# A change to a kernel

A Trainium2 kernel in raw Bass. Each change is traced through the code before it is run; then its result is given, and at the end why.

## The inputs

From the reference program:

~~~python
D_MODEL = 2048
BATCH = 1
SEQ = 256
DEPTH = 1
POOL_WIDTH = 1024
POOL_GROUPS = 4
POOL_WINDOWS = (2, 4, 8, 16)
POOL_GROUP_DIM = POOL_WIDTH // POOL_GROUPS
CONF_WIDTH = 1024
CONF_KERNEL = 31
SCONV_WIDTH = 1024
SCONV_KERNEL = 3
N_BRANCH = 3
OFF_POOL = POOL_WIDTH
OFF_CONF = OFF_POOL + 2 * CONF_WIDTH
OFF_SCONV = OFF_CONF + 3 * SCONV_WIDTH
D_IN = OFF_SCONV + N_BRANCH * D_MODEL
D_FF = 5504
FFN_KERNEL = 3
EPS = 1e-6
DEPTH_2 = 2
GRID_W = 64
CTX_LEN = 256
HD = 64
H_A = 8
D_A = H_A * HD
H_B = 12
HKV_B = 4
D_B = H_B * HD
KV_B = HKV_B * HD
H_C = 6
NOPE_C = 128
ROPE_DIM = 64
QK_C = NOPE_C + ROPE_DIM
V_C = 128
D_C = H_C * V_C
Q_LORA = 768
KV_LORA = 512
D_MIX = D_A + D_B + D_C
N_IN = 3 * D_A + D_B + 2 * KV_B + Q_LORA + KV_LORA + ROPE_DIM + D_MIX
NA_ROWS = 8
NA_COLS = 16
SW_WINDOW = 128
SW_BLOCK = 128
Q_BLOCK = 128
ROPE_BASE = 10000.0
ADA_SCALE = 0.5
NEG_INF = -1e30
_drawn_inputs = setup_inputs
def setup_inputs(seed=0):
    out = dict(first_inputs(seed))
    for name, value in second_inputs(seed + 1).items():
        if name != "x":
            out[name + "_2"] = value
    return out
def setup_inputs(seed=0):
    import zlib
    import numpy as np
    out = dict(_drawn_inputs(seed))
    spreads = {}
    factors = {'gate_b': 8.0,
     'pool_scale': 2.673,
     'conf_conv_b': 4.894,
     'conf_ln_g': 3.374,
     'conf_ln_b': 8.0,
     'ctx_2': 3.242,
     'norm_w_2': 8.0,
     'b_ada_2': 8.0,
     'qn_a_2': 8.0,
     'kn_a_2': 8.0,
     'rpb_a_2': 8.0,
     'qn_b_2': 8.0,
     'kn_b_2': 8.0,
     'sink_b_2': 8.0,
     'qa_norm_2': 8.0,
     'kva_norm_2': 8.0,
     'w_qb_2': 4.386,
     'qn_c_2': 8.0,
     'kn_c_2': 8.0}
    for name, (base, spread) in spreads.items():
        noise = np.random.default_rng([zlib.crc32(name.encode()), seed]).standard_normal(out[name].shape)
        drawn = base * np.exp(spread * noise) if base else spread * noise
        out[name] = __import__('jax').numpy.asarray(drawn.astype(out[name].dtype))
    for name, factor in factors.items():
        out[name] = (out[name] * factor).astype(out[name].dtype)
    return out
~~~

## The kernel

This version passes the check below. Parts that the changes do not touch are left out, as marked.

~~~python
from contextlib import ExitStack
import numpy as np
import concourse.bass as bass
from concourse import mybir
F32 = mybir.dt.float32
F32R = mybir.dt.float32r
ALU = mybir.AluOpType
ACT = mybir.ActivationFunctionType
AX_X = mybir.AxisListType.X
P = 128
D = 2048
S = 256
KD = D // P
EPS = 1e-6
SLOTS = 8
HI_SLOTS = 4
QW = 8 * P
BANKS = 4
S_BANK, T_BANK, O_BANK = 2, 4, 6
BIASES = 2
LATE = 3
AHEAD = 3
BR = 1024
KB = BR // P
POOL_CONV = 6
POOL_WINDOWS = (2, 4, 8, 16)
PADW = 16
CONF_K = 31
SCONV_K = 3
D_FF = 5504
FF_CH = D_FF // P
FF_GROUP = 8
FF_GROUPS = FF_CH // FF_GROUP
FF_REST = FF_CH - FF_GROUPS * FF_GROUP
FF_K = 3
LAYERS = 2
HD = 64
H_A, H_B, HKV_B, H_C = 8, 12, 4, 6
QK_C = 192
NOPE = 128
Q_LORA, KV_LORA = 768, 512
SW_WINDOW = 128
GRID_W = 64
NA_ROWS, NA_COLS = 8, 16
# ... lines 45 to 51 stand in the diff
    for t, (nq, m) in list(enumerate(zip(quarters, mods), 0)):
        if t == 0 and before:
            for _ in range(before):
                out[0]["pre"].append((pos, a))
                if a % 8 == 7:
                    for lag, what in enumerate(("rows", "fold", "add")):
                        out[lag][what].append(a // 8)
                pos, a = pos + 1, a + 1
        out[t].update(pos=pos, cpos=cpos, nq=nq)
        pos += nq
        cpos += nq
        for _ in range(m):
            out[t]["mods"].append((pos, a))
            if a % 8 == 7:
                for lag, what in enumerate(("rows", "fold", "add")):
                    out[min(t + 1 + lag, n - 1)][what].append(a // 8)
            pos, a = pos + 1, a + 1
    assert a % 8 == 0
    return out
FFN_WEAVE = weave([2] * 2 * FF_GROUP + [1] * KD, MOD_FFN)
REST_WEAVE = weave([2] * 2 * FF_REST + [1] * KD, [0] * (2 * FF_REST + KD))
Z_SPLIT = [(2, 6, 8), (4, 5, 7)]
Z_BEFORE = 8
MOD_OUT = [0] + [2] * 12 + [0] * 3
Z_WEAVE = [weave([2] * Z_SPLIT[0][0], [0] * KD), weave([2] * Z_SPLIT[1][0], [0] * KD, Z_BEFORE)]
OUT_WEAVE = weave([2] * KD, MOD_OUT)
FFN_BLOCKS = sum(MOD_FFN) // 8
FFN_Q = 3 * KD + sum(MOD_FFN)
Z_MODS = [0, Z_BEFORE]
OUT_BLOCK = FF_GROUPS * FFN_BLOCKS
Z_BLOCK = OUT_BLOCK + sum(MOD_OUT) // 8
assert Z_BLOCK + Z_BEFORE // 8 == ADA_BLOCKS
PHASES = [("conf", 32, 16), ("sconv", 48, 24), ("pool", 16, 8), ("mix", 2, 8),
          ("br_c", 48, 32), ("br_a", 48, 32), ("br_b", 48, 32), ("wo", 32, 16),
          ("ffn_rest", 4 * FF_REST + 16, 2 * FF_REST + 16), ("ffn", FFN_Q * FF_GROUPS, 32 * FF_GROUPS)]
for _l in range(LAYERS):
    _n = Z_SPLIT[_l]
    PHASES += [(f"z{_l}", 2 * _n[0] + Z_MODS[_l], _n[0]), (f"a{_l}", 24, 12), (f"za{_l}", 2 * _n[1], _n[1]),
               (f"b{_l}", 20, 10), (f"zb{_l}", 2 * _n[2], _n[2]), (f"c{_l}", 22, 11), (f"kvb{_l}", 12, 12),
               (f"qb{_l}", 9, 9), (f"out{_l}", 32 + (0 if _l else sum(MOD_OUT)), 16)]
Q0, T0 = {}, {}
_q = _t = 0
for _name, _nq, _nt in PHASES:
    Q0[_name], T0[_name] = _q, _t
    _q, _t = _q + _nq, _t + _nt
NQ = _q
def _banks():
    banks, free, last = [], [], {}
    for name, _, nt in PHASES:
        for t in range(nt):
            ts = len(banks)
            b = ts % 2 if name[:2] in ("za", "zb") else ts % BANKS
            banks.append(b)
# ... lines 105 to 113 left out
def _converted():
    of = []
    for name, nq, _ in PHASES:
        own = set()
        if name == "ffn":
            own = {FFN_Q * g + pos for g in range(FF_GROUPS) for e in FFN_WEAVE for pos, _ in e["mods"]}
        elif name in ("z0", "z1"):
            l = int(name[1])
            own = {pos for e in Z_WEAVE[l] for pos, _ in e["pre"] + e["mods"]}
        elif name == "out0":
            own = {pos for e in OUT_WEAVE for pos, _ in e["mods"]}
# ... lines 125 to 128 left out
C0 = {name: next(c for c, s in enumerate(SQ) if s >= Q0[name]) for name, _, _ in PHASES}
FFN_C = 3 * KD
FF_LOOP = 3
def used(s, d):
    return P * CHUNKS.get(s, 8) if isinstance(d, int) and d == 0 else QW
# ... lines 134 to 155 left out
STAGE = {name: n + 1 for n, name in enumerate(STAGES)}
def repeat(eng, count, body, peel=0):
    n = count - peel
    if n > 1:
        with eng.Fori(0, n) as i:
            body(i)
    elif n == 1:
        body(0)
    for i in range(n, count):
        body(i)
def pick(t, j, a, b):
    if isinstance(j, int):
        return t[:, j, a:b]
    return t[:, bass.ds(j, 1), a:b].rearrange("p o c -> p (o c)")
def build(nc, stream, xT, ctxT, params, consts, natten, out):
# ... lines 171 to 174 left out
    def region(name, size):
        at[name] = top[0]
        top[0] += (size + 31) // 32 * 32
        assert top[0] <= nc.sbuf_usable_end, (name, top[0], nc.sbuf_usable_end)
    def sb(name, shape, dt, where, off=0):
        return nc.alloc_sbuf_tensor_at(name, [P] + list(shape), dt, offset=at[where] + off)
    region("raw", SLOTS * QW * 4)
# ... lines 182 to 189 left out
    raw = sb("raw", [SLOTS, QW], F32, "raw")
    wlo = sb("wlo", [SLOTS, QW], F32R, "raw")
    whi = sb("whi", [HI_SLOTS, QW], F32R, "whi")
    X = sb("X", [KD, 2 * S], F32, "x")
# ... lines 194 to 237 left out
    def pv(name, i, n=1):
        if isinstance(i, int):
# ... lines 240 to 244 left out
    with ExitStack() as ctx:
        psum = ctx.enter_context(nc.psum_tensor("psum", [P, 8, 512], F32))
        def sem(name):
            return ctx.enter_context(nc.semaphore(name))
        raw_in = [sem(f"raw_in{i}") for i in range(SLOTS)]
        hi_ready = sem("hi_ready")
        lo_ready = sem("lo_ready")
        weights_used = sem("weights_used")
        psum_free = sem("psum_free")
        params_in = sem("params_in")
        x_in = sem("x_in")
        ctx_in = sem("ctx_in")
        vector_stage = sem("vector_stage")
        sq_ready = sem("sq_ready")
        sq_used = sem("sq_used")
        stat_ready = sem("stat_ready")
        sqrt_ready = sem("sqrt_ready")
        cat_tmp = sem("cat_tmp")
        cat_hi = sem("cat_hi")
        cat_lo = sem("cat_lo")
        sig_ready = sem("sig_ready")
        sig_used = sem("sig_used")
        gate_ready = sem("gate_ready")
        piece_ready = sem("piece_ready")
        piece_hi = sem("piece_hi")
        piece_lo = sem("piece_lo")
        conv_pool = sem("conv_pool")
        conv_ready = sem("conv_ready")
        mean_ready = sem("mean_ready")
        ln_ready = sem("ln_ready")
        ln_act = sem("ln_act")
        acc_hi = sem("acc_hi")
        c_sig = sem("c_sig")
        rows_ready = sem("rows_ready")
        fold_ready = sem("fold_ready")
        rope_in = sem("rope_in")
        rot_ready = sem("rot_ready")
        rot_used = sem("rot_used")
        vt_ready = sem("vt_ready")
        vt_used = sem("vt_used")
        s_ready = sem("s_ready")
        max_ready = sem("max_ready")
        exp_ready = sem("exp_ready")
        probs_ready = sem("probs_ready")
        t_ready = sem("t_ready")
        pt_ready = sem("pt_ready")
        o_ready = sem("o_ready")
        o_used = sem("o_used")
        bias_in = [sem(f"bias_in{i}") for i in range(BIASES)]
        csq_ready = sem("csq_ready")
        csq_used = sem("csq_used")
        col_used = sem("col_used")
        mean_sq_ready = sem("mean_sq_ready")
        root_ready = sem("root_ready")
        rk_ready = sem("rk_ready")
        spread_ready = sem("spread_ready")
        spread_used = sem("spread_used")
# ... lines 302 to 308 stand in the diff
        rsq_used = sem("rsq_used")
        norm2_hi = sem("norm2_hi")
        norm2_lo = sem("norm2_lo")
        scaled_ready = sem("scaled_ready")
        h_hi = sem("h_hi")
        h_lo = sem("h_lo")
        ones = cv("ones")
        halves = cv("halves")
        jobs = []
        src_no = cat_no = pair_no = 0
        def job(name, srcs, n, width, scale=(), cat=(), after=None, roped=False, eps=EPS, at_=None, pairs=None):
            nonlocal src_no, cat_no, pair_no
            jobs.append(dict(name=name, srcs=srcs, n=n, width=width, scale=scale, cat=cat, after=after,
                             roped=roped, no=len(jobs), src0=src_no, cat0=cat_no, eps=eps, at=at_, pairs=pairs,
                             pair0=pair_no))
            src_no += len(srcs)
            cat_no += len(cat)
            pair_no += KD // 2 if pairs else 0
        def whole(ap):
            return (ap, ones, 0, P)
        def xjob(name, gname, goff, after, cat):
            srcs = [whole(X[:, k, 0:S]) for k in range(KD)]
            if cat:
                pieces = [(X[:, k, 0:S], [(0, S, pv(gname, goff + k), None)], hcat, k) for k in range(KD)]
                job(name, srcs, D, S, cat=pieces, after=after)
            else:
                job(name, srcs, D, S, scale=[(X[:, k, 0:S], pv(gname, goff + k), 0, P) for k in range(KD)],
                    after=after)
        JOBS_OF = {}
        def group(name, fill):
            a = len(jobs)
            fill()
            JOBS_OF[name] = range(a, len(jobs))
        def rst_of(j, p0=0, p1=P):
            w = jobs[j]["width"]
            if jobs[j]["at"]:
                return jobs[j]["at"][1][p0:p1]
            return cq_rst[p0:p1, 0:w] if jobs[j]["name"] == "cq" else rst[p0:p1, j % 2, 0:w]
        def sum_of(j):
            if jobs[j]["at"]:
                c = jobs[j]["at"][0]
                return psum[:, 7, c:c + S]
            return psum[:, 4 + j % 2, 0:jobs[j]["width"]]
        def running(name, acc, c, dst, pairs=None, eps=EPS):
            job(name, [whole(acc)], D, S, eps=eps, at_=(c, dst), pairs=pairs)
        group("norm1", lambda: xjob("norm1", "norm1_g", 0, None, True))
        group("ln", lambda: job("ln", [whole(conv[:, k, :]) for k in range(KB)], BR, S, after="centered"))
        group("norm2", lambda: running("norm2", racc[:, 0, 0:S], 0, rst[:, 0, 0:S]))
        group("hc0", lambda: running("hc0", racc[:, 0, S:2 * S], S, rst[:, 0, S:2 * S], (0, 1)))
        group("hx0", lambda: running("hx0", racc[:, 1, 0:S], 0, rst[:, 1, 0:S], (0, 0), EPS * EPS))
        group("final", lambda: running("final", racc[:, 1, S:2 * S], S, fin_rst[:, :]))
        def chunks_w(l):
            return 2 * S if l == 0 else S
# ... lines 362 to 400 left out
        def projections(name, l):
# ... lines 402 to 405 left out
            def heads_at(js, tile0):
                for n, j in enumerate(js):
                    t = tile0 + n
                    at_(t + 2, "sum", j, 0, 1)
# ... lines 410 to 413 left out
            if name in "ab":
# ... lines 415 to 419 left out
                for n, v in enumerate(VTS_OF[f"{name}{l}"]):
                    at_(nt - nv_ + n + 2, "vt", v, nt - nv_ + n)
            else:
# ... lines 423 to 431 left out
                at_(5, "sum", ckv, 0, 4)
# ... lines 433 to 436 left out
                at_(10, "sum", cq, 0, 3)
                at_(k0, "sq", cq, 3, 6, 10)
                at_(k0 + 1, "sum", cq, 3, 6)
# ... lines 440 to 453 left out
                for n, v in enumerate(VTS_OF[f"c{l}"]):
# ... lines 455 to 462 left out
            order = ("sum", "fin", "kpe", "rope", "vt", "cat", "col", "kfin", "spread", "qfin", "sq", "csq")
# ... lines 464 to 485 left out
        YCAT = [(0, 4), (4, 8), (8, 10), (10, 12), (12, 14), (14, 16)]
# ... lines 487 to 491 left out
        def pair_of(l, kind, c, qt):
            q0 = P * qt
            ctx_q = qt >= 2
            k0, nk = (S, S) if ctx_q else (0, 2 * S)
            u = dict(no=len(pairs), kind=kind, c=c, nk=nk, k0=k0, q0=q0, bias=None, swa=None, sink=None,
                     scale=(QK_C if kind == "c" else HD) ** -0.5)
            halves_ = [slice(HD * a, HD * a + HD) for a in range(2)]
            if kind == "a":
                u.update(qk=[[(qkv[r, c, q0:q0 + P], qkv[r, 4 + c, k0:k0 + nk]) for r in halves_]], v=[P * c, P * c + HD],
                         nv=HD, y=X[:, c, q0:q0 + P])
# ... lines 502 to 504 left out
            elif kind == "b":
                t = c // 3
                u.update(qk=[[(qkv[r, c, q0:q0 + P], qkv[r, 6 + t, k0:k0 + nk]) for r in halves_]], v=[P * t, P * t + HD],
                         nv=HD, y=X[:, 4 + c, q0:q0 + P], sink=H_B * l + B_ORDER[2 * c])
                assert B_ORDER[2 * c + 1] == B_ORDER[2 * c] + 3
                if not ctx_q:
                    u["swa"] = qt
            else:
                u.update(qk=[[(cqk[:, 2 * c + a, q0:q0 + P], cqk[:, KN + 2 * c + a, k0:k0 + nk]) for a in range(2)],
                             [(cqk[r, QROPE + c, q0:q0 + P], cqk[r, KR + c, k0:k0 + nk]) for r in halves_]],
                         v=[P * (2 * c), P * (2 * c + 1)], nv=P, y=X[:, 10 + 2 * c:12 + 2 * c, q0:q0 + P])
# ... lines 516 to 526 left out
        def beside(kind, l):
            n, slots = len(PAIRS_OF[f"{kind}{l}"]), 4 * Z_SPLIT[l]["ab".index(kind) + 1]
            at = {2 + p * (slots - 3) // (n + 1): p for p in range(n + 2)}
            assert len(at) == n + 2 and max(at) < slots
            z0 = sum(Z_SPLIT[l][:"ab".index(kind) + 1])
            for s, p in at.items():
                assert p < 2 or pairs[PAIRS_OF[f"{kind}{l}"][p - 2]]["c"] + (0 if kind == "a" else 4) < z0 + (s - 2) // 4
# ... lines 534 to 542 left out
        def _(sp):
            sp.dma_start(par[:, :], params).then_inc(params_in, 16)
            sp.dma_start(X[:, :, 0:S], xT).then_inc(x_in, 16)
            sp.dma_start(con[:, :], consts[:, 0:CO["invcount"]]).then_inc(params_in, 16)
            sp.dma_start(invcount[:, :], consts[:, CO["invcount"]:]).then_inc(params_in, 16)
            def load(n0, i):
                for k in range(SLOTS):
                    n = n0 + SLOTS * i + k
                    sp.wait_ge(weights_used, n + 1)
                    src = stream[n] if isinstance(n, int) else \
                        stream[bass.ds(n, 1)].rearrange("a p c -> p (a c)")
                    sp.dma_start(raw[:, k, :], src).then_inc(raw_in[k], 16)
            n = 0
            while n < NQ:
                turns = 0
                while n % SLOTS == 0 and n + SLOTS * (turns + 1) <= NQ and \
                        not any(n + SLOTS * turns + k in CHUNKS for k in range(SLOTS)):
                    turns += 1
                if turns:
                    repeat(sp, turns, lambda i: load(n, i))
                    n += SLOTS * turns
                else:
                    sp.wait_ge(weights_used, n + 1)
                    w = used(n, 0)
                    sp.dma_start(raw[:, n % SLOTS, 0:w], stream[n][:, 0:w]).then_inc(raw_in[n % SLOTS], 16)
                    n += 1
            done = [(0, 4), (4, 8), (8, 12), (12, 15), (15, 16)]
            for a, b in done:
                sp.wait_ge(x_tile, XT["out1"] + b)
                sp.dma_start(out[:, a:b, :], X[:, a:b, 0:S]).then_inc(out_done, 16)
            sp.wait_ge(out_done, 16 * len(done))
        @block.scalar
        def _(act):
            def hi(c, d=0):
                if isinstance(d, int) and c + d >= NC:
                    return
                s = SQ[c]
                slot = s % SLOTS
                act.wait_ge(raw_in[slot], 16 * (s // SLOTS + 1) + 16 // SLOTS * d)
                act.wait_ge(weights_used, (SQ[c - HI_SLOTS] + SLOTS if c >= HI_SLOTS else HI_SLOTS + c) + d + 1)
                n = used(s, d)
                act.activation(whi[:, c % HI_SLOTS, 0:n], raw[:, slot, 0:n], ACT.Copy).then_inc(hi_ready, 1)
            def plain(name, nq, step, peel=0):
# ... lines 586 to 588 left out
                repeat(act, nq // step, body, peel)
            def squares(j, a, b):
                J = jobs[j]
                for m in range(a, b):
                    ap, _, p0, p1 = J["srcs"][m]
# ... lines 594 to 601 left out
            def cat_hi_part(J, m):
                _, parts, cat, k = J["cat"][m]
                n = J["cat0"] + m
                act.wait_ge(cat_tmp, n + 1)
                for a, b, _, shift in parts:
# ... lines 607 to 611 left out
            def run_job(j):
                J = jobs[j]
# ... lines 614 to 622 left out
            def of_tile(func, dst, bank, s, d, no, nb, bias=0.0, width=S):
                act.wait_ge(weights_used, s + d + SLOTS + 1)
# ... lines 625 to 627 left out
            def square(no, ring, d, srcs, scales):
                for m, (ap, scale) in enumerate(zip(srcs, scales)):
# ... lines 630 to 654 left out
            repeat(act, 4, conf)
# ... lines 656 to 664 left out
            repeat(act, 2, sconv)
# ... lines 666 to 673 left out
            def branch(name, r):
# ... lines 675 to 686 left out
                repeat(act, 2, body)
# ... lines 688 to 697 left out
            def y_hi(l, g):
                a, b = YCAT[g]
# ... lines 700 to 702 left out
                act.activation(hcat[:, a:b, 0:chunks_w(l)], X[:, a:b, 0:chunks_w(l)], ACT.Copy).then_inc(ycat_hi, 1)
# ... lines 704 to 708 left out
            def wo(i):
                for k in range(8):
                    hi(C0["wo"] + k + AHEAD, 8 * i)
                    if k % 2 == 1:
# ... lines 713 to 715 left out
                        act.activation(pick(hcat, 4 * i + t, 0, S), pick(X, 4 * i + t, 0, S), ACT.Identity,
                                       scale=pv("norm2_g", 4 * i + t)).then_inc(norm2_hi, 1)
                        square(RS["wo"] + t, t % 2, d, [lambda: pick(X, 4 * i + t, 0, S)], [1.0])
            repeat(act, 4, wo)
            def ffn(weave_, c0, cb, n, g=0, at_=None):
                for t, e in enumerate(weave_):
                    hi(c0 + e["cpos"] + AHEAD, FFN_Q * g)
                    c, d = (t - 1) // 2, FF_GROUP * g
# ... lines 724 to 734 left out
            def rest_extra(t):
                if t == 0:
                    root(JOBS_OF["norm2"][0])
                if t >= 2 * FF_REST:
# ... lines 739 to 741 left out
                    square(RS["ctx"] + k, k % 2, 0, [lambda: X[:, k, S:2 * S]], [1.0])
            def ctx_extra(t):
                m = t - 2 * FF_GROUP
# ... lines 745 to 748 left out
            def finished(k):
                act.wait_ge(x_tile, XT["ffn"] + k + 1)
                act.wait_ge(rsq_used, RS["ffn"] + k + 1)
                square(RS["ffn"] + k, k % 2, 0, [lambda: X[:, k, 0:S]] * 2, [fin_gain[:, k:k + 1], 1.0])
            def last_extra(t):
# ... lines 754 to 757 left out
                if t > 2 * FF_GROUP:
                    finished(t - 2 * FF_GROUP - 1)
            ffn(REST_WEAVE, C0["ffn_rest"], 0, FF_REST, at_=rest_extra)
            repeat(act, FF_LOOP, lambda g: ffn(FFN_WEAVE, C0["ffn"], FF_REST, FF_GROUP, g))
            for g in range(FF_LOOP, FF_GROUPS):
                ffn(FFN_WEAVE, C0["ffn"] + FFN_C * g, FF_REST + FF_GROUP * g, FF_GROUP,
                    at_=ctx_extra if g == FF_LOOP else last_extra)
            finished(KD - 1)
            def projected(name, l):
                tiles_, items = projections(name, l)
                first = T0[f"{name}{l}"]
                for u, (s, nq) in enumerate(t[0:2] for t in tiles_):
# ... lines 770 to 774 left out
            def for_heads(todo, first, l):
                for it in sorted(todo, key=lambda it: it[0] not in ("sq", "csq")):
                    if it[0] == "fin":
                        root(it[1])
                    elif it[0] == "csq":
# ... lines 780 to 783 left out
                        if C["psum"]:
                            act.wait_ge(weights_used, tiles_of_c[l][C["tile"]][0] + SLOTS + 1)
# ... lines 786 to 803 left out
            def probabilities(no):
# ... lines 805 to 809 left out
                for h in range(2):
# ... lines 811 to 814 left out
                    if u["kind"] == "c":
                        i, qt = 2 * u["c"] + h, u["q0"] // P
# ... lines 817 to 830 left out
            def z_beside(kind, l, carry):
                name, us = f"z{kind}{l}", PAIRS_OF[f"{kind}{l}"]
                at = beside(kind, l)
                z0 = sum(Z_SPLIT[l][:"ab".index(kind) + 1])
# ... lines 835 to 848 left out
            for l in range(LAYERS):
# ... lines 850 to 858 left out
                for t, e in enumerate(Z_WEAVE[l]):
# ... lines 860 to 880 left out
                if l:
                    plain(f"out{l}", 32, 8, peel=1)
                    continue
                for t, e in enumerate(OUT_WEAVE):
# ... lines 885 to 889 left out
                    square(RS["out0"] + t, t % 2, 0, [lambda: X[:, t, 0:S], lambda: X[:, t, S:2 * S]], [1.0, 1.0])
        @block.vector
        def _(vec):
# ... lines 893 to 896 left out
            def lo(c, d=0, dc=None):
                if isinstance(d, int) and c + d >= NC:
                    return
                s = SQ[c]
                slot = s % SLOTS
# ... lines 902 to 905 left out
            def tile_done(s, d):
                vec.wait_ge(weights_used, s + d + SLOTS + 1)
            def axpy(dst, src, scalar):
                return vec.scalar_tensor_tensor(dst, src, scalar, dst, ALU.mult, ALU.add)
            def cat_lo_part(J, m):
# ... lines 911 to 913 left out
                for a, b, _, shift in parts:
# ... lines 915 to 920 left out
            def deviation(j):
                J = jobs[j]
# ... lines 923 to 934 left out
            def cat_chunk(j, m):
                J = jobs[j]
                if m < len(J["cat"]):
# ... lines 938 to 941 left out
                    for a, b, weight, _ in parts:
# ... lines 943 to 952 left out
            def pair(j, m):
                _, c = jobs[j]["pairs"]
                n = jobs[j]["pair0"] + m
                if m < KD // 2:
                    vec.wait_ge(h_hi, n + 1)
                    vec.tensor_tensor(scaled[:, n % 2, :, :], X[:, 2 * m:2 * m + 2, S * c:S * c + S],
# ... lines 959 to 993 left out
            repeat(vec, 4, conf)
# ... lines 995 to 1029 left out
            repeat(vec, 2, sconv)
# ... lines 1031 to 1064 left out
            def branch(name):
                def body(i):
                    for k in range(24):
                        s, d = Q0[name] + k, 24 * i
                        lo(C0[name] + k + AHEAD, d)
                        if k % 3 == 2:
                            t = k // 3
                            no = SIG[name] + t
                            acc = pick(X, 8 * i + t, S, 2 * S)
# ... lines 1074 to 1087 left out
                repeat(vec, 2, body)
# ... lines 1089 to 1114 left out
            def y_lo(l, g):
                a, b = YCAT[g]
                w = chunks_w(l)
                vec.wait_ge(ycat_hi, len(YCAT) * l + g + 1)
                vec.tensor_tensor(hcat[:, a:b, 2 * S:2 * S + w], X[:, a:b, 0:w], hcat[:, a:b, 0:w].bitcast(F32),
                                  ALU.subtract).then_inc(ycat_lo, 1)
# ... lines 1121 to 1158 left out
            def add_up(bank, j):
                xj = pick(X, j, 0, S)
# ... lines 1161 to 1173 left out
            def wo(i):
                for k in range(8):
# ... lines 1176 to 1184 left out
                    vec.scalar_tensor_tensor(pick(hcat, j, 2 * S, 3 * S), pick(X, j, 0, S), pv("norm2_g", j),
                                             pick(hcat, j, 0, S).bitcast(F32), ALU.mult,
                                             ALU.subtract).then_inc(norm2_lo, 1)
            repeat(vec, 4, wo)
# ... lines 1189 to 1193 left out
            def mod_add(e, block0):
                for b in e["add"]:
                    vec.wait_ge(fold_ready, block0 + b + 1)
                    for c in range(2):
                        j = 4 * block0 + 4 * b
                        dst = ada_t[:, c, j:j + 4] if isinstance(j, int) else ada_t[:, c, bass.ds(j, 4)]
                        vec.tensor_tensor(dst, psum[:, 6, 8 * (b % 2):8 * (b % 2) + 8].rearrange("p (j c) -> p j c", c=2)[:, :, c],
                                          pv("b_ada", j, 4), ALU.add)
            def ffn(weave_, c0, q0, t0, cb, block0, n, g=0, at_=None):
                d = FFN_Q * g
                for t, e in enumerate(weave_):
# ... lines 1205 to 1208 left out
                    s = q0 + e["pos"] + e["nq"] - 1
                    tile_done(s, d)
                    if t < 2 * n:
                        c, v, cd = t // 2, t % 2, FF_GROUP * g
# ... lines 1213 to 1242 left out
            def ctx_extra(t):
                m = t - 2 * FF_GROUP
# ... lines 1245 to 1254 left out
            repeat(vec, FF_LOOP, lambda g: ffn(FFN_WEAVE, C0["ffn"], Q0["ffn"], T0["ffn"], FF_REST, 0, FF_GROUP, g))
            for g in range(FF_LOOP, FF_GROUPS):
                ffn(FFN_WEAVE, C0["ffn"] + FFN_C * g, Q0["ffn"] + FFN_Q * g, T0["ffn"] + 32 * g,
                    FF_REST + FF_GROUP * g, FFN_BLOCKS * g, FF_GROUP, at_=ctx_extra if g == FF_LOOP else last_extra)
            stage("x_ffn")
            def projected(name, l):
                tiles_, items = projections(name, l)
                for u, (s, nq) in enumerate(t[0:2] for t in tiles_):
# ... lines 1263 to 1305 left out
            def maxima(no):
# ... lines 1307 to 1324 left out
                if u["kind"] == "c":
                    qt = u["q0"] // P
# ... lines 1327 to 1353 left out
            def z_done(l, z):
# ... lines 1355 to 1357 left out
                vec.tensor_tensor(X[:, z, 0:w], psum[:, BANK[T0[name] + t], 0:w], tmp[:, no % 2, 0:w],
                                  ALU.mult).then_inc(psum_free, 1)
                vec.drain().then_inc(sig_used, 1)
            def z_beside(kind, l, carry):
                name, us = f"z{kind}{l}", PAIRS_OF[f"{kind}{l}"]
                at = beside(kind, l)
                z0 = sum(Z_SPLIT[l][:"ab".index(kind) + 1])
# ... lines 1365 to 1370 left out
                        maxima(us[p])
                    if s % 2 == 0:
                        lo(C0[name] + s // 2 + AHEAD)
                    if s < len(carry):
                        for_heads(carry[s], l)
                    if s == 1:
                        stage(f"{kind}{l}")
                    if p is not None and p >= 2:
                        gated(us[p - 2])
                    if p is not None and p < len(us):
                        norms(us[p])
                z_done(l, z0 + n - 1)
            def gate_col(c, j):
                return ada_t[:, c, j:j + 1] if isinstance(j, int) else ada_t[:, c, bass.ds(j, 1)]
            for l in range(LAYERS):
                w = chunks_w(l)
                if l == 0:
                    lo(C0["z0"] + AHEAD)
                deviation(JOBS_OF[f"hx{l}"][0])
                for m in range(KD // 2 + 1):
                    pair(JOBS_OF[f"hx{l}"][0], m)
                    if l and m <= AHEAD:
                        lo(C0["z1"] + m)
                deviation(JOBS_OF["hc1" if l else "final"][0])
                vec.wait_ge(spilled, 16 * (l + 1))
                for t, e in enumerate(Z_WEAVE[l]):
                    s = Q0[f"z{l}"] + e["pos"]
                    if t:
                        lo(C0[f"z{l}"] + e["cpos"] + AHEAD)
                    lo(C0[f"z{l}"] + e["cpos"] + 1 + AHEAD)
                    if l:
                        pair(JOBS_OF["hc1"][0], 2 * t)
                        pair(JOBS_OF["hc1"][0], 2 * t + 1)
                    z_done(l, t)
                    mod_rows(e, s + 1, 0)
                    mod_add(e, Z_BLOCK)
                if l:
                    pair(JOBS_OF["hc1"][0], KD // 2)
                fence()
                for kind in "ab":
                    z_beside(kind, l, projected(kind, l))
                carry = projected("c", l)
                stage(f"c{l}")
                us = PAIRS_OF[f"c{l}"]
                n = len(us)
                for p in range(n + 3):
                    if p < n:
                        maxima(us[p])
                    if p < len(carry):
                        for_heads(carry[p], l)
                    if 1 <= p <= n:
                        norms(us[p - 1])
                    if p >= 3:
# ... lines 1424 to 1431 stand in the diff
                        fence()
                    tile_done(s, d)
                    for c in range(w // S):
                        xj = pick(X, j, S * c, S * c + S)
                        last = vec.scalar_tensor_tensor(xj, psum[:, bank, S * c:S * c + S],
                                                        gate_col(c, 48 * l + 2 * KD + j), xj, ALU.mult, ALU.add)
                    last.then_inc(psum_free, 1)
                def out_tiles(i):
                    for k in range(8):
                        lo(C0["out1"] + k + AHEAD, 8 * i)
                        if k % 2 == 1:
# ... lines 1443 to 1449 stand in the diff
                        for k in range(2):
                            if 2 * t + k + AHEAD < 32:
                                lo(C0["out0"] + 2 * t + k + AHEAD)
                        s = Q0["out0"] + e["pos"] + 1
                        out_tile(0, t, BANK[T0["out0"] + t], s, 0)
                        vec.drain().then_inc(x_tile, 1)
                        mod_rows(e, s, 0)
                        mod_add(e, OUT_BLOCK)
                stage(f"out{l}")
        @block.tensor
        def _(pe):
            def weight(c, col, n=P):
                return whi[:, c % HI_SLOTS, col:col + n], wlo[:, SQ[c] % SLOTS, col:col + n]
            def tile(s, d, ts, td, cat, c0, loff, width, nq=2, nch=8, k0=0, ready=None, beside_=None):
                pe.wait_ge(psum_free, FREE[ts] + td)
                dst = psum[:, BANK[ts], 0:width]
                for q in range(nq):
                    pe.wait_ge(lo_ready, s + q + d + 1)
                    if ready:
                        ready(q)
                    for k in range(nch):
                        kk = k0 + 8 * q + k
                        h, l_ = weight(s + q, P * k)
                        pe.matmul(dst, h, cat[:, kk, c0:c0 + width], start=(q == 0 and k == 0), stop=False)
                        pe.matmul(dst, h, cat[:, kk, c0 + loff:c0 + loff + width], start=False, stop=False)
                        last = pe.matmul(dst, l_, cat[:, kk, c0:c0 + width], start=False,
                                         stop=(q == nq - 1 and k == nch - 1))
                        if k == nch - 1:
                            last.then_inc(weights_used, 1)
                        if beside_ and k % 4 == 3:
                            beside_(2 * q + k // 4)
            def tiles(name, count, step, cat, c0, loff, width, skip=0):
                def body(i, t0=0):
                    for t in range(t0, step):
                        tile(C0[name] + 2 * t, 2 * step * i, T0[name] + t, step * i, cat, c0, loff, width)
                if not skip:
                    repeat(pe, count // step, body)
                else:
                    body(0, skip)
# ... lines 1489 to 1497 stand in the diff
                        last = pe.matmul(psum[32 * g:32 * g + 32, 4 + a // 8 % 2, :], cs[:, j, :],
                                         raw[:, s % SLOTS, 512 * k:512 * k + 512], start=(j < 4), stop=(j >= 12))
                    last.then_inc(weights_used, 1)
            def mod_fold(e, block0):
                for b in e["fold"]:
                    pe.wait_ge(rows_ready, block0 + b + 1)
                    for j in range(4):
                        o_ = 8 * (b % 2) + 2 * j
                        last = pe.matmul(psum[:, 6, o_:o_ + 2], arow[:, b % 2, P * j:P * j + P], cv("fold"),
                                         start=True, stop=True)
                    last.then_inc(fold_ready, 1)
            def first_two(name, ready):
                s, t, width = C0[name], T0[name], S
                pe.wait_ge(psum_free, t + 2)
                def one(tile_, kk):
                    h, l_ = weight(s + 2 * tile_ + kk // 8, P * (kk % 8))
                    dst = psum[:, (t + tile_) % BANKS, 0:width]
                    pe.matmul(dst, h, hcat[:, kk, 0:width], start=(kk == 0), stop=False)
                    pe.matmul(dst, h, hcat[:, kk, 2 * S:2 * S + width], start=False, stop=False)
                    return pe.matmul(dst, l_, hcat[:, kk, 0:width], start=False, stop=(kk == KD - 1))
                pe.wait_ge(lo_ready, s + 3)
                for kk in range(KD):
                    ready(kk)
                    last = one(0, kk)
                    if kk < 8:
                        one(1, kk)
                last.then_inc(weights_used, 3)
                pe.wait_ge(lo_ready, s + 4)
                for kk in range(8, KD):
                    last = one(1, kk)
                last.then_inc(weights_used, 1)
            def pair_ready(j, kk):
                if kk % 2 == 0:
                    pe.wait_ge(h_lo, jobs[j]["pair0"] + kk // 2 + 3)
            def ctx_part(tile_, q):
                s = C0["z0"] + 2 * tile_ + q
                pe.wait_ge(lo_ready, s + 1)
                dst = psum[:, (T0["z0"] + tile_) % BANKS, S:2 * S]
                for k in range(8):
                    kk = 8 * q + k
                    h, l_ = weight(s, P * k)
                    pe.matmul(dst, h, hcat[:, kk, S:2 * S], start=(kk == 0), stop=False)
                    pe.matmul(dst, h, hcat[:, kk, 3 * S:4 * S], start=False, stop=False)
                    pe.matmul(dst, l_, hcat[:, kk, S:2 * S], start=False, stop=(kk == KD - 1))
            def sums(j, a, b):
                J = jobs[j]
                w = J["width"]
                dst = sum_of(j)
                if J["at"]:
                    pe.wait_ge(stat_ready, j)
                elif a == 0 and j >= 2:
                    pe.wait_ge(stat_ready, j - 1)
                for m in range(a, b):
                    _, sel, p0, p1 = J["srcs"][m]
# ... lines 1552 to 1558 left out
            def cat_ready(j):
                J = jobs[j]
                pe.wait_ge(cat_lo, J["cat0"] + len(J["cat"]))
            pe.sem_inc(weights_used, SLOTS)
# ... lines 1563 to 1584 left out
            def branch(name, cat, c0, loff, k0):
# ... lines 1586 to 1590 left out
                repeat(pe, 2, body)
# ... lines 1592 to 1605 left out
            def late(q0, d, t0, td, nch, ready):
                for first in (True, False):
                    if not first:
                        ready()
                    for t in range(LATE):
                        if first:
                            pe.wait_ge(psum_free, t0 + t + td + 1)
                        for kk in range(nch - 1) if first else (nch - 1,):
                            h, l_ = weight(q0 + t, P * kk)
                            if first and kk == 0:
                                pe.wait_ge(lo_ready, q0 + t + d + 1)
# ... lines 1617 to 1622 left out
            def ffn(weave_, c0, q0, t0, cb, block0, n, g=0, at_=None, first=None):
                def ready(k):
                    pe.wait_ge(piece_lo, FF_GROUP * g + (PIECE["ffn"] + cb + k + 2))
                dc, td = FFN_C * g, 32 * g
                for t, e in enumerate(weave_):
# ... lines 1628 to 1633 left out
                    elif t >= 2 * n + LATE:
                        tile(s, dc, t0 + t, td, thirdcat, 0, S, S, nq=1, nch=n)
                    mod_fold(e, FFN_BLOCKS * g + block0)
                    mod_quarters(e["mods"], q0, FFN_Q * g)
# ... lines 1638 to 1642 left out
            with pe.Fori(0, FF_LOOP) as g_:
                ffn(FFN_WEAVE, C0["ffn"], Q0["ffn"], T0["ffn"], FF_REST, 0, FF_GROUP, g_)
            for g_ in range(FF_LOOP, FF_GROUPS):
                ffn(FFN_WEAVE, C0["ffn"] + FFN_C * g_, Q0["ffn"] + FFN_Q * g_, T0["ffn"] + 32 * g_,
                    FF_REST + FF_GROUP * g_, FFN_BLOCKS * g_, FF_GROUP,
                    at_=JOBS_OF["hc0"][0] if g_ == FF_LOOP else None)
            def projected(name, l):
                tiles_, items = projections(name, l)
                first = T0[f"{name}{l}"]
                for u, (s, nq, nch, cat, k0, w) in enumerate(t[0:6] for t in tiles_):
# ... lines 1653 to 1661 left out
            def for_heads(todo, first, l):
                for it in todo:
                    if it[0] == "sum":
# ... lines 1665 to 1709 left out
            def scores(no):
# ... lines 1711 to 1713 left out
                for m, both in enumerate(u["qk"]):
                    for h, (q, k) in enumerate(both):
# ... lines 1716 to 1761 left out
            for l in range(LAYERS):
# ... lines 1763 to 1779 left out
                for t, e in enumerate(Z_WEAVE[l]):
# ... lines 1781 to 1802 left out
                def y_ready(q):
                    pe.wait_ge(ycat_lo, len(YCAT) * l + (2, len(YCAT))[q])
# ... lines 1805 to 1808 left out
                for t, e in enumerate(OUT_WEAVE):
# ... lines 1810 to 1812 left out
                    mod_quarters(e["mods"], Q0["out0"], 0)
        @block.gpsimd
        def _(pool):
# ... lines 1816 to 1830 left out
                pool.drain()
            pool.wait_ge(sig_used, SIG["sconv"] + 2)
            for c in range(KB):
                piece(PIECE["sconv"] + c, 0, hcat, c, S, 2 * S)
                taps(c // 4, 8 * (c % 4), 8)
            for t in range(KB):
                piece(PIECE["pooled"] + t, 0, thirdcat, t, 0, S)
            for t in range(KB):
                piece(PIECE["mixed"] + t, 0, hcat, KB + t, S, 2 * S)
            for c in range(2, POOL_CONV):
                taps(c, 0, CONF_K)
            pool.drain().then_inc(conv_pool, 1)
            for t in range(KD):
                piece(PIECE["acc"] + t, 0, hcat, t, S, 2 * S)
            pool.wait_ge(vector_stage, STAGE["acc_cat"])
            pool.dma_start(X[:, :, S:2 * S], ctxT).then_inc(ctx_in, 16)
            def add_square(no, ring, d, acc):
                pool.wait_ge(rsq_ready, no + d + 1)
                pool.tensor_tensor(acc, acc, rsq[:, ring, 0:acc.shape[-1]], ALU.add)
                pool.drain().then_inc(rsq_used, 1)
            def wo(i):
                for t in range(4):
                    add_square(RS["wo"] + t, t % 2, 4 * i, racc[:, 0, 0:S])
            pool.sem_inc(rsq_used, 2)
            pool.memset(racc[:, :, :], 0.0)
            pool.drain()
            repeat(pool, 4, wo)
            pool.drain().then_inc(sq_ready, 1)
            for c in range(FF_REST):
                piece(PIECE["ffn"] + c, 0, thirdcat, c, 0, S)
            for k in range(KD):
                add_square(RS["ctx"] + k, k % 2, 0, racc[:, 0, S:2 * S])
            pool.drain().then_inc(sq_ready, 1)
            def ffn_group(g):
                for c in range(FF_GROUP):
                    piece(PIECE["ffn"] + FF_REST + c, FF_GROUP * g, thirdcat, c, 0, S)
            repeat(pool, FF_GROUPS, ffn_group)
            for k in range(KD):
                add_square(RS["ffn"] + k, k % 2, 0, racc[:, 1, :])
            pool.drain().then_inc(sq_ready, 2)
            def biases_in(name):
                for n in PAIRS_OF[name]:
                    b = pairs[n]["bias"]
                    if b is not None:
                        if b >= BIASES:
                            prev = next(u for u in pairs if u["bias"] == b - BIASES)
                            pool.wait_ge(max_ready, prev["no"] + 1)
                        l, c, qt = biases[b]
                        pool.dma_start(bias[:, b % BIASES, :, :], natten[l, c, qt]).then_inc(bias_in[b % BIASES], 16)
            for l in range(LAYERS):
                r = resid.rearrange("p (k t) -> p k t", k=KD)[:, :, 0:S]
                pool.wait_ge(vector_stage, STAGE["out0" if l else "x_ffn"])
# ... lines 1883 to 1892 stand in the diff
                        add_square(RS["out0"] + k, k % 2, 0, racc[:, 0, :])
                    pool.drain().then_inc(sq_ready, 2)
def _quarters(w):
    k, m = w.shape
    kp = -(-k // (8 * P)) * 8 * P
    if kp != k:
        w = np.concatenate([w, np.zeros((kp - k, m), w.dtype)])
    return w.reshape(kp // (8 * P), 8, P, m // P, P).transpose(3, 0, 2, 1, 4).reshape(m // P, kp // (8 * P), P, QW)
def _stream(w):
    w_in = _quarters(w["w_in"][0])
    parts = []
    def put(a):
        parts.append(a.reshape(-1, P, QW))
    put(w_in[[KB + c + 8 * g for c in range(8) for g in range(2)]])
    put(w_in[[24 + c + o for c in range(8) for o in (8, 16, 0)]])
    put(w_in[0:8])
    put(w["pool_w"][0].reshape(2, 2, 2, P, 2, P).transpose(0, 3, 1, 4, 2, 5))
    for proj, g in (("sconv_proj", 2), ("pool_proj", 0), ("conf_proj", 1)):
        put(np.concatenate([w_in[48 + 16 * g:64 + 16 * g], _quarters(w[proj][0])], axis=1))
    put(_quarters(w["w_o"][0]))
    up = _quarters(w["ffn_up"][0])
    ada = w["w_ada_2"].reshape(LAYERS, 8, 2, P, 12, 512).transpose(0, 4, 1, 3, 2, 5).reshape(-1, P, QW)
    def put_woven(weave_, tiles_, mod0):
        for e, t in zip(weave_, tiles_):
            for _, a_ in e["pre"]:
                put(ada[mod0 + a_])
            put(t)
            for _, a_ in e["mods"]:
                put(ada[mod0 + a_])
    for g in range(-1, FF_GROUPS):
        b = FF_REST + FF_GROUP * (g + 1)
        a = 0 if g < 0 else FF_REST + FF_GROUP * g
        weave_ = FFN_WEAVE if g >= 0 else REST_WEAVE
        tiles_ = [up[c + FF_CH * v] for c in range(a, b) for v in range(2)] + list(_quarters(w["ffn_down"][0][P * a:P * b]))
        put_woven(weave_, tiles_, 8 * FFN_BLOCKS * max(g, 0))
    for l in range(LAYERS):
        u = w["w_in_2"][l]
        qa, ka, va, qb, kb, vb, cq, ckv, kpe, z = np.split(
            u, [512, 1024, 1536, 2304, 2560, 2816, 3584, 4096, 4160], axis=1)
        zq = _quarters(np.concatenate([z[:, :512], _heads(z[:, 512:1280], 1), z[:, 1280:]], axis=1))
        na, nb = Z_SPLIT[l][0], sum(Z_SPLIT[l][:2])
        put_woven(Z_WEAVE[l], zq[:na], 8 * Z_BLOCK)
        put(_quarters(np.concatenate([qa, ka, va], axis=1)))
        put(zq[na:nb])
        put(_quarters(np.concatenate([_heads(qb, 1), kb, vb], axis=1)))
        put(zq[nb:])
        put(_quarters(np.concatenate([ckv, kpe, kpe, cq], axis=1)))
        kv = w["w_kvb_2"][l].reshape(KV_LORA, H_C, 2, P)
        put(_quarters(kv.transpose(0, 2, 1, 3).reshape(KV_LORA, -1)))
        q = w["w_qb_2"][l].reshape(Q_LORA, H_C, QK_C)
        put(_quarters(np.concatenate([part for t in range(0, H_C, 2) for part in (
            q[:, t:t + 2, NOPE:].reshape(Q_LORA, -1), q[:, t, :NOPE], q[:, t + 1, :NOPE])], axis=1)))
# ... lines 1945 to 1958 left out
def _params(w):
# ... lines 1960 to 1976 left out
    return np.ascontiguousarray(np.concatenate([f[n] for n, _ in PARAMS], axis=1))
def _consts():
# ... lines 1979 to 1994 left out
    assert not swa[:P, :P].any() and not swa[P:, P:].any()
# ... lines 1996 to 1999 left out
    return np.concatenate([f[n] for n, _ in CONSTS], axis=1).astype(np.float32)
# ... lines 2001 to 2015 left out
def kernel(**inputs):
# ... lines 2017 to 2019 left out
    arrays = {
        "stream": _stream(w), "xT": _tokens(w["x"][0]), "ctxT": _tokens(w["ctx_2"][0]), "params": _params(w),
# ... lines 2022 to 2031 left out
~~~

## The check

Each version is built for the chip and then run in the instruction-level simulator with its race detector on. The run must end, and the outputs must be finite and agree with the reference within bounds. A version can fail by a data race, a semaphore race, a deadlock, NaN or inf, wrong values, a read of memory that it has not written, or a refusal by the build. The simulator fills memory that was never written with NaN and refuses most reads of bytes that still belong to an earlier tile.

## Change 1, to the kernel above

~~~diff
--- before.py
+++ after.py
@@ -45,7 +45,8 @@
 NEG = -1e30
 B_ORDER = [3 * (2 * t + a) + i for t in range(2) for i in range(3) for a in range(2)]
 ADA_BLOCKS = LAYERS * 3 * D // 512
-MOD_FFN = [0, 2] + [1, 1, 2] * 4 + [1, 1] + [0] * LATE + [1] * 12 + [0]
+MOD_FFN = [0, 2, 2] + [0, 2, 2] * 4 + [0] + [0] * LATE + [2, 2, 0] * 3 + [0] * 4
+assert len(MOD_FFN) == 2 * FF_GROUP + KD and sum(MOD_FFN) == 32
 def weave(quarters, mods, before=0):
     out, pos, cpos, a, n = [], 0, 0, 0, len(quarters)
     out = [dict(pre=[], mods=[], rows=[], fold=[], add=[]) for _ in range(n)]
@@ -302,7 +303,7 @@
         ycat_hi = sem("ycat_hi")
         ycat_lo = sem("ycat_lo")
         spilled = sem("spilled")
-        resid_in = sem("resid_in")
+        resid_in = [sem(f"resid_in{i}") for i in range(2)]
         out_done = sem("out_done")
         x_tile = sem("x_tile")
         rsq_ready = sem("rsq_ready")
@@ -1424,8 +1425,9 @@
                         gated(us[p - 3])
                     for g in {n: (0,), n + 1: (1,), n + 2: (2, 3, 4, 5)}.get(p, ()):
                         y_lo(l, g)
-                vec.wait_ge(resid_in, 48 if l else 32)
                 def out_tile(l, j, bank, s, d):
+                    if isinstance(j, int) and j % 8 == 0:
+                        vec.wait_ge(resid_in[j // 8], 48 if l else 32)
                     if l == 0:
                         xj = X[:, j, 0:S]
                         vec.scalar_tensor_tensor(xj, xj, pv("final_g", j), fin_rst[:, :], ALU.mult, ALU.mult)
@@ -1443,7 +1445,10 @@
                             out_tile(1, 4 * i + k // 2, BANK[T0["out1"] + k // 2], Q0["out1"] + k, 8 * i)
                             vec.drain().then_inc(x_tile, 1)
                 if l:
-                    repeat(vec, 4, out_tiles, peel=1)
+                    out_tiles(0)
+                    out_tiles(1)
+                    out_tiles(2)
+                    out_tiles(3)
                 else:
                     gains(1)
                     for t, e in enumerate(OUT_WEAVE):
@@ -1489,9 +1494,11 @@
                     with pe.Fori(1, count // step) as i:
                         body(i)
             def mod_quarters(mods, q0, d):
-                for pos, a in mods:
+                for m, (pos, a) in enumerate(mods):
                     s, q = q0 + pos, a % 8
-                    pe.wait_ge(raw_in[s % SLOTS], 16 * (s // SLOTS + 1) + 16 // SLOTS * d)
+                    if m % 2 == 0:
+                        for s_ in (q0 + pos_ for pos_, _ in mods[m:m + 2]):
+                            pe.wait_ge(raw_in[s_ % SLOTS], 16 * (s_ // SLOTS + 1) + 16 // SLOTS * d)
                     for k in range(2):
                         j = 2 * q + k
                         g = j % 4
@@ -1883,10 +1890,12 @@
                 pool.dma_start(r, X[:, :, 0:S]).then_inc(spilled, 16)
                 pool.wait_ge(vt_used, VTS_OF[f"a{l}"][-1] + 1)
                 biases_in(f"a{l}")
-                pool.wait_ge(ycat_lo, len(YCAT) * (l + 1))
-                pool.dma_start(X[:, :, 0:S], r).then_inc(resid_in, 16)
+                for a, b, done in ((0, 8, 2), (8, KD, len(YCAT))):
+                    pool.wait_ge(ycat_lo, len(YCAT) * l + done)
+                    pool.dma_start(X[:, a:b, 0:S], r[:, a:b, :]).then_inc(resid_in[a // 8], 16)
+                    if l == 0:
+                        pool.dma_start(X[:, a:b, S:2 * S], ctxT[:, a:b, :]).then_inc(resid_in[a // 8], 16)
                 if l == 0:
-                    pool.dma_start(X[:, :, S:2 * S], ctxT).then_inc(resid_in, 16)
                     pool.memset(racc[:, 0, :], 0.0)
                     pool.drain()
                     for k in range(KD):
~~~

### Trace

1. The hunks in order.
   - `MOD_FFN`: a new distribution of the 32 modulation quarters over the 32 steps of an FFN group. It moves stream positions, raw slots and the steps of `rows`, `fold`, `add` (PSUM banks 4, 5, 6).
   - `resid_in`: one semaphore becomes two.
   - `out_tile`: a wait on `resid_in[j // 8]` at j = 0 and 8 replaces one wait before all tiles.
   - `out_tiles`: `repeat(vec, 4, out_tiles, peel=1)` becomes four calls with integer i.
   - `mod_quarters`: PE waits for the `raw_in` of two quarters at every even m.
   - Pool: the residual and ctx reloads into X are split into chunks 0:8 and 8:16; the first is issued at `ycat_lo` 6l+2.

2. The new list. Its length is 3+12+1+3+9+4 = 32 and its sum is 4+16+12 = 32, so the assert holds. `FFN_BLOCKS` stays 4, `FFN_Q` stays 80, and `OUT_BLOCK`, `Z_BLOCK` and `ADA_BLOCKS` are unchanged. `_stream` uses the same weave in `put_woven`, so host and device agree.

3. Steps of the blocks, by hand.
   - Block 0 sits at t = 1, 2, 4, 5: rows 6, fold 7, add 8.
   - Block 1 at 7, 8, 10, 11: rows 12, fold 13, add 14.
   - Block 2 at 13, 14, 19, 20: rows 21, fold 22, add 23.
   - Block 3 at 22, 23, 25, 26: rows 27, fold 28, add 29.

   None is clamped by `n - 1`, and none falls in the late steps 16 to 18, whose mods are empty.

4. Does PE overwrite a bank still being read? Matmuls go to bank `4 + a // 8 % 2`. Block 2 returns to bank 4 at t=13, and PE passed `pe.wait_ge(rows_ready, block0 + b + 1)` for block 0 at t=7. Block 3 returns to bank 5 at t=22 after the t=13 fold. Block 0 of the next group follows the t=22 fold.
   In bank 6, fold 1 (t=13) must follow the Vector add of block 0 (t=8). With four tile banks, tile 13 needs tile 9 freed, and Vector frees it after step 8. Fold 2 at 22 against add 14, fold 3 at 28 against add 23, and the next fold at 7 against add 29 all have at least five steps between them. The Trainium skill says two engines in one bank and quadrant collide; `psum_free` keeps these apart.

5. Can denser mods starve the eight-slot ring? SP loads n after `weights_used >= n + 1`, with `pe.sem_inc(weights_used, SLOTS)` at the start, so quarter n-8 must be consumed.
   Up tiles: from the second quarter c of tile t to c+3 is 3 + m_t + m_{t+1}, at most 7. `hi(c+3)` then needs SQ(c)-1, the first quarter of tile t, and that was converted earlier.
   Down tiles: 3 plus three consecutive counts of `[2, 2, 0]` also gives 7, so everything before c must be consumed.

6. Is that a cycle in the down tiles? `hi(c+3)` already requires `SQ[c - HI_SLOTS + 3]`, that is c-1, through its `weights_used` wait. The addition is the mods between c-1 and c. Worst case t=23: the mods of step 22 lie behind fold 22, which needs the rows of Vector step 21. That step needs conversions Scalar issued by step 21 and PE's tile 21. None of these needs Scalar's step 23.
   At the late tiles, `hi` for step 21 is nine positions after step 16 and needs tile 17 consumed, the very tile the `whi` wait names. `hi` for step 22 needs tile 18, likewise c-4. No cycle results.

7. Group wrap in `Fori`. The waits use the first group's `SQ[c - HI_SLOTS] + d`, where c-4 lies in `ffn_rest`, which has no mods. Steps 27 to 31 now have no mods either, so the four preceding quarters have the same spacing in every group. FFN_Q = 80 is a multiple of 8 and FFN_C = 48 of 4, so the slots repeat.

8. The paired wait in `mod_quarters`. At m=0 PE waits for s and s+1. Loading s+1 needs s-7 consumed, which is before s, so PE does not wait on itself. The mods of one step are consecutive in the stream. Counts are 2 in FFN and out0 and 8 in `pre`, all even, so every second quarter was waited for on PE itself before its matmul. The load s+8 cannot raise the same semaphore until s is consumed, so no other increment can meet the wait. With g the value adds 2·80g = 160g, ten loads per slot.

9. Residual reload: are X[:, 0:8] still in use at `ycat_lo` 6l+2? Groups 0 and 1 of `YCAT` are (0,4) and (4,8). The last access of those chunks before the reload is `y_lo`, which reads X and fires `.then_inc(ycat_lo, 1)`, after waiting for `ycat_hi` of the same group. In layer 0 w = 2S, so the ctx columns are read too. Later `gated` calls belong to kind c, with `y=X[:, 10 + 2 * c:12 + 2 * c, ...]`; group 2 covers (8,10). The early DMA touches 0:8 only. The second waits for all six groups. PE's `y_ready` uses the same 2 and 6, though it reads `hcat`, not X.

10. Is the DRAM spill complete before it is read back? Vector passes `vec.wait_ge(spilled, 16 * (l + 1))` before any of these `y_lo`, so `ycat_lo` carries that order. Layer 1's spill comes after Pool's `add_square` calls for `RS["out0"]`, which need every `x_tile` of layer 0 and so follow both resid waits, so it cannot overwrite the DRAM being read.

11. Counts. In layer 0 each `resid_in` gets 16 from r and 16 from ctx: 32. The wait for 32 is the sum of both DMAs, so a partial mixture cannot meet it; the Trainium skill warns about shared semaphores for an intermediate value. Layer 1 adds 16: 48.

12. Do all X reads lie behind a wait? Layer 0 calls `out_tile(0, t, ...)` with integer t: waits at 0 and 8. Layer 1 has j = 4i + k//2, integer because of the unrolling: waits at 0 (i=0) and 8 (i=2). Without unrolling `isinstance(j, int)` would fail in `Fori`; the new calls cover it. While Vector updates chunks 0 to 7, the second DMA writes 8 to 15, disjoint bytes. Scalar's squares and SP's output follow `x_tile`. The body of `gains(1)` is left out, so whether it touches X is not decided by printed lines.

13. Unrolled `lo` with integer d. i=3, k=5..7 gives c+d at or above NC and returns, as the peeled turn did. For i=0, `used` may consult `CHUNKS`, but out1 has full 2048-row weights, two whole quarters per tile. PE and Scalar loops keep the same totals.

14. Shapes. `r` is rearranged to [P, KD, S] and `r[:, a:b, :]` matches X[:, a:b, 0:S]; `ctxT` was copied whole into the 3-D `X[:, :, S:2 * S]`, so a slice of it is legal. One more semaphore is within the 256 on the core, of which some are reserved.

15. Weighing. No fault stands. The riskiest new access is the early DMA into X[:, 0:8], closed by `y_lo`'s increment and the kind-c output range; next is the ring at distance 7, closed by the `whi` wait on c-1. The unseen remainder is `gains` and the middle of the FFN steps. The forecast is that the version passes.

Verdict before the run: it passes the check (chance of passing: 86 in 100).

### Result

The version passed the check. It also gave the right result on a Trainium2 chip.

## Why change 1 passed

A near version failed with a semaphore race:

~~~text
SemaphoreRace: DVE (I-10649) waits for semaphore $164 resid_in >= 32, which can be met by Pool (I-31173) (incremented it to 16), Pool (I-31174) (incremented it to 32) and also by Pool (I-31176) (incremented it to 48), Pool (I-31177) (incremented it to 64): on hardware the wait may pass after either.
~~~

From that version to this one:

~~~diff
--- before.py
+++ after.py
@@ -304,5 +304,5 @@
         ycat_lo = sem("ycat_lo")
         spilled = sem("spilled")
-        resid_in = sem("resid_in")
+        resid_in = [sem(f"resid_in{i}") for i in range(2)]
         out_done = sem("out_done")
         x_tile = sem("x_tile")
@@ -1428,5 +1428,5 @@
                 def out_tile(l, j, bank, s, d):
                     if isinstance(j, int) and j % 8 == 0:
-                        vec.wait_ge(resid_in, (64 if l else 0) + (16 if l else 32) * (1 + j // 8))
+                        vec.wait_ge(resid_in[j // 8], 48 if l else 32)
                     if l == 0:
                         xj = X[:, j, 0:S]
@@ -1893,7 +1893,7 @@
                 for a, b, done in ((0, 8, 2), (8, KD, len(YCAT))):
                     pool.wait_ge(ycat_lo, len(YCAT) * l + done)
-                    pool.dma_start(X[:, a:b, 0:S], r[:, a:b, :]).then_inc(resid_in, 16)
+                    pool.dma_start(X[:, a:b, 0:S], r[:, a:b, :]).then_inc(resid_in[a // 8], 16)
                     if l == 0:
-                        pool.dma_start(X[:, a:b, S:2 * S], ctxT[:, a:b, :]).then_inc(resid_in, 16)
+                        pool.dma_start(X[:, a:b, S:2 * S], ctxT[:, a:b, :]).then_inc(resid_in[a // 8], 16)
                 if l == 0:
                     pool.memset(racc[:, 0, :], 0.0)
~~~

The easiest place to break is the residual reload. Pool issues the DMA into X[:, 0:8] at `ycat_lo` 6l+2 and the one into X[:, 8:16] at 6l+6, so Vector can start its first output tiles while the second half is landing.

The near version counted all four layer 0 reloads on one `resid_in` and waited for 32 before tile 0. Its message says that wait can be met by Pool I-31173 and I-31174 and also by I-31176 and I-31177. The likely mapping is the first pair for chunks 0:8 and the second for 8:16, since that is the code's order. The rule that decides it is behind the message: where DMAs share a semaphore, a DMA's increment that a wait does not count must be ordered after the wait or after the DMA increments that it counts, and the second pair is ordered after neither. The Trainium skill gives the mechanism: a DMA's 16 increments come from engines that finish independently, so DMAs sharing a semaphore can fill each other's count.

Here `.then_inc(resid_in[a // 8], 16)` and `vec.wait_ge(resid_in[j // 8], 48 if l else 32)` pair each half with its own semaphore. In layer 0 each gets 16 + 16 = 32, so the wait needs both of its DMAs whole. Layer 1 adds 16, issued only after Pool's `add_square` calls for `RS["out0"]`, whose `rsq_ready` follows every `x_tile` of layer 0, behind both layer 0 waits. The four integer calls of `out_tiles` make the waits at j = 0 and j = 8 exist in layer 1.

The trace in hindsight. The forecast was right. Step 11 decided it: 32 is the full sum per semaphore; step 10's order keeps layer 1 out.

Step 15 is false in "closed by the `whi` wait on c-1". At t=23, `hi(c+3)` lies 3 + 2 + 0 + 2 = 7 positions on, so its load needs the last mod of step 22 consumed, which comes after c-1; step 6's dependency argument closes that.

These recounts stand: length and sum 32, folds at 7, 13, 22 and 28, and 160g.

Step 4's bank reuse and step 13's weight widths lean partly on left-out lines, and step 12 left `gains(1)` open. The pass settles these for the simulator, and the chip gave the right result.

To carry over. When one reload is split into several DMAs that a consumer awaits half by half, check that every increment a wait does not count is ordered after the wait or after the increments it counts, or give each half its own semaphore.
